# A change to a kernel

A Trainium2 kernel in raw Bass. Each change is traced through the code before it is run; then its result is given, and at the end why.

## The inputs

From the reference program:

~~~python
D_MODEL = 2048
BATCH = 1
SEQ = 256
DEPTH = 1
D_HGRN = D_MODEL // 2
HGRN_HEAD_DIM = 128
HGRN_HEADS = D_HGRN // HGRN_HEAD_DIM
D_CONV = D_MODEL - D_HGRN
D_MIX = D_HGRN + D_CONV
CONV_WIDTH = 3
CHUNK = 64
D_FF = -(-8 * D_MODEL // (3 * 256)) * 256
EPS = 1e-6
SPLIT_SIZES = (D_HGRN, D_HGRN, D_HGRN, D_HGRN, D_HGRN, D_CONV, D_CONV, D_CONV)
D_IN_PROJ = sum(SPLIT_SIZES)
SPLIT_OFFSETS = [int(o) for o in np.cumsum(SPLIT_SIZES)[:-1]]
N_HEADS_MLA = 8
Q_LORA_RANK = 512
KV_LORA_RANK = 512
QK_NOPE_DIM = 128
QK_ROPE_DIM = 64
QK_HEAD_DIM = QK_NOPE_DIM + QK_ROPE_DIM
V_HEAD_DIM = 128
MLA_WIDTH = N_HEADS_MLA * V_HEAD_DIM
N_HEADS_SB = 8
SB_HEAD_DIM = 128
SB_WIDTH = N_HEADS_SB * SB_HEAD_DIM
D_FF_2 = -(-8 * D_MODEL // (3 * 256)) * 256
D_IN = Q_LORA_RANK + KV_LORA_RANK + QK_ROPE_DIM + 3 * SB_WIDTH + 2 * D_MODEL
Q_BLOCK = 128
ROPE_THETA = 10000.0
_drawn_inputs = setup_inputs
def setup_inputs(seed=0):
    out = dict(first_inputs(seed))
    for name, value in second_inputs(seed + 1).items():
        if name != "x":
            out[name + "_2"] = value
    return out
def setup_inputs(seed=0):
    import zlib
    import numpy as np
    out = dict(_drawn_inputs(seed))
    spreads = {}
    factors = {'hgrn_norm_w': 6.934,
     'ffn_norm_w': 4.356,
     'final_norm_w': 2.677,
     'g_norm1_2': 7.138,
     'g_norm2_2': 4.209,
     'g_q_latent_2': 8.0,
     'g_kv_latent_2': 8.0,
     'g_q_head_2': 8.0,
     'g_k_head_2': 8.0}
    for name, (base, spread) in spreads.items():
        noise = np.random.default_rng([zlib.crc32(name.encode()), seed]).standard_normal(out[name].shape)
        drawn = base * np.exp(spread * noise) if base else spread * noise
        out[name] = __import__('jax').numpy.asarray(drawn.astype(out[name].dtype))
    for name, factor in factors.items():
        out[name] = (out[name] * factor).astype(out[name].dtype)
    return out
~~~

## The kernel

This version passes the check below. Parts that the changes do not touch are left out, as marked.

~~~python
import math
import concourse.bass as bass
from concourse import mybir
P = 128
T = 256
D = 2048
KT = D // P
FF = 5632
FC = FF // P // 2
HEADS = 8
EPS = 1e-6
NEG = -1.0e30
# ... lines 13 to 23 left out
COLS = [("attn", 16), ("ffn", 16), ("fin", 16), ("g1", 16), ("g2", 16), ("b_ada", 96), ("hgrn", 8),
        ("conv", 24), ("lb", 16), ("gql", 4), ("gkl", 4), ("gqn", 1), ("gkn", 1), ("gqp", 1), ("gqs", 1),
        ("gkp", 1), ("gks", 1), ("freq", 1), ("sgn", 1), ("eps", 1), ("eps2", 1), ("lnsc", 1), ("one", 1), ("zero", 1)]
CONSTS = ["ident", "ones", "trif", "trib", "strict", "sbm"]
# ... lines 28 to 32 left out
G, SPL, LA = 8, 5, 2
RLAG = 4
KNL = 5
QPL = 2
LATL = 2
# ... lines 38 to 44 stand in the diff
LEVELS = [64, 32, 16, 8, 4, 2, 1]
def offsets(parts):
    out, at = {}, 0
    for name, n in parts:
# ... lines 49 to 54 left out
def weight_order():
    o = []
    def n(w, ns, ks):
        o.append((w, "n", list(ns), list(ks)))
    def k(w, ns, ks):
        o.append((w, "k", list(ns), list(ks)))
    Q, ZF, ZB, V, G, CB, CC, CH = (8 * i for i in range(8))
    a = range(16)
    for what, j in phase1():
        if what == "f":
            k("w_in", [Q, Q + 1, Q + 2, Q + 3, ZF, ZB], a)
        elif what == "q":
            n("w_in", [Q + j, Q + j + 1], a)
        elif what == "v":
            k("w_in", range(V + j, V + j + 4), a)
        elif what == "z":
            n("w_in", [ZF + j, ZB + j], a)
        elif what == "g":
            n("w_in", [G + j, G + j + 1], a)
        elif what == "c":
# ... lines 75 to 131 left out
class Engine:
# ... lines 133 to 135 left out
    def put(self, fn, waits, sem, inc=1):
        need = {}
        for w in waits:
# ... lines 139 to 145 left out
        self.ops.append(([(s.handle, v) for s, v in need.values()], fn, sem.handle, inc))
        sem.value += inc
        return (sem, sem.value)
    def run(self, e):
        for waits, fn, sem, inc in self.ops:
            for s, v in waits:
                e.wait_ge(s, v)
            ins = fn(e)
            if inc:
                ins.then_inc(sem, inc)
class Buf:
# ... lines 157 to 160 left out
    def take(self):
        assert not self.busy
        self.busy = True
        return list(self.free)
    def drop(self, *tokens):
        self.free = list(tokens)
        self.busy = False
# ... lines 168 to 177 left out
class Operand:
    def __init__(self, hi, lo, n, both=None):
        self.hi = [hi[:, j * T:(j + 1) * T] for j in range(n)]
        self.lo = [lo[:, j * T:(j + 1) * T] for j in range(n)]
        self.both = both
        self.tok = [None] * n
def build(nc, io, names):
# ... lines 185 to 187 left out
    for g in order:
        bl = blocks_of(g)
        groups.append((g, nb, bl))
# ... lines 191 to 194 left out
    RAW = NRAW
# ... lines 196 to 200 left out
    region("raw", RAW * 8192)
# ... lines 202 to 204 left out
    region("consts", len(CONSTS) * 512)
# ... lines 206 to 209 left out
    region("cact", 8192)
# ... lines 211 to 228 left out
            raise AssertionError(("no room", self.spans, n))
    psum = [nc.psum_tensor(f"bank{i}", [P, 512], F32).__enter__()[:, :] for i in range(8)]
    M = Ring([Buf(psum[i]) for i in range(4)])
    S = [Buf(psum[4 + i]) for i in range(4)]
# ... lines 233 to 239 stand in the diff
    s_pe, s_act, s_dve, s_pool = sem("s_pe"), sem("s_act"), sem("s_dve"), sem("s_pool")
    PE, AC, DV, PO, SP = Engine(), Engine(), Engine(), Engine(), Engine()
    def pe(fn, *w, s=s_pe):
        return PE.put(fn, w, s)
    def act(fn, *w, s=s_act):
        return AC.put(fn, w, s)
    def dve(fn, *w, s=s_dve):
        return DV.put(fn, w, s)
# ... lines 248 to 250 left out
    def need_table(func):
        name = TABLES.get(func, table[0])
        if name != table[0]:
            table[0] = name
            AC.put(lambda e: e.preload_act_table_set(name), (), s_act, 0)
    def af(out, in_, func, *w, scale=1.0, bias=None, accum=None, s=s_act):
        need_table(func)
        def go(e):
            kw = {}
            if bias is not None:
                kw["bias"] = bias
            if accum is not None:
                kw["accum_out"] = accum
            return e.activation(out, in_, func, scale=scale, **kw)
        return act(go, *w, s=s)
    def tt(out, a, b, op, *w, s=s_dve):
        return dve(lambda e: e.tensor_tensor(out, a, b, op), *w, s=s)
# ... lines 268 to 273 left out
    def ptt(out, a, b, op, *w):
        return pool(lambda e: e.tensor_tensor(out, a, b, op), *w)
    def mm(e, out, st, mv, start, stop):
        return e.matmul(out, st, mv, start=start, stop=stop)
    def tr(e, out, in_, ident):
        return e.transpose(out, in_, ident)
    consts = sb(at["consts"], len(CONSTS) * P)
    cv = {n: consts[:, i * P:(i + 1) * P] for i, n in enumerate(CONSTS)}
# ... lines 282 to 287 left out
    cact = sb(at["cact"], D)
    def col(name, j=0, n=1):
        return cols[:, COL[name] + j:COL[name] + j + n]
    XO, _ = offsets([("ada", 96), ("lb", 16), ("c1", 16), ("la", 16), ("t0", 16), ("cA", 16), ("cB", 16), ("wp", 16),
                     ("gqk", 1), ("mx", 8), ("sum", 8), ("rl", 2)])
    def cx(name, j=0, n=1):
        return colx[:, XO[name] + j:XO[name] + j + n]
    def vec(ap, off, dims):
        return bass.AP(tensor=ap.tensor, offset=ap.offset + off, ap=[list(ap.ap[0])] + [list(d) for d in dims])
    def pair(off, n):
        t = sb(off, 2 * n * T, F32R)
        both = [vec(t, j * T, [[n * T, 2], [1, T]]) for j in range(n)]
# ... lines 300 to 302 left out
    A1 = Operand.__new__(Operand)
    A1.hi, A1.lo, A1.tok = A.hi, A.lo, [None] * KT
    X = sb(at["X"], KT * T)
    rawt = [sb(at["raw"] + 8192 * i, 2048) for i in range(RAW)]
    splt = [sb(at["spl"] + 1024 * G * i, 2 * G * P, F32R) for i in range(SPL)]
    Call = pair(at["C"], 22)
    def tiles(t, j, n=1):
        return t[:, j * T:(j + n) * T]
    def load(k, out, src, *w, eng=SP):
        return eng.put(lambda e: e.dma_start(out, src), w, s_ld[k], 16)
    raw_seq = []
    ada_order = [j for _, a0, b0 in ADA for j in range(a0, b0)]
    raw_free = [[] for _ in range(RAW)]
    raw_state = {"issued": 0, "done": 0}
    raw_tok = {}
    def issue_loads(most=RAW):
        while raw_state["issued"] < len(raw_seq) and raw_state["issued"] - raw_state["done"] < most:
            n = raw_state["issued"]
            what, i = raw_seq[n]
            src = io["stream"][i] if what == "w" else io["ada"][i]
            slot = n % RAW
            raw_tok[(what, i)] = (SP.put(lambda e, o=rawt[slot], s=src: e.dma_start(o, s),
                                         raw_free[slot], s_raw[slot], 16), slot)
            raw_state["issued"] += 1
    def issue_half(u, i):
# ... lines 328 to 333 stand in the diff
    spl_free = [[] for _ in range(SPL)]
    spl_tok = {}
    piece_tok = {}
    ada_tok = {}
    def ada_step(i):
        j = ada_order[i]
        t, slot = raw_tok[("a", i)]
        r = rawt[slot]
        assert cact_tok[0] is not None
        tok = dve(lambda e: e.tensor_tensor_reduce(
            out=r, in0=r, in1=cact, scale=1.0, scalar=col("b_ada", j), op0=ALU.mult, op1=ALU.add,
            accum_out=cx("ada", j)), t, cact_tok[0])
        ada_tok[j] = tok
        raw_done(tok)
    split_state = {"hi": 0, "lo": 0}
    cact_tok = [None]
    def raw_of(p):
# ... lines 351 to 356 stand in the diff
    def split_lo(p):
        r, t = raw_of(p)
        h, lo = splt[p % SPL][:, 0:G * P], splt[p % SPL][:, G * P:2 * G * P]
        spl_tok[p] = tt(lo, r, h.bitcast(F32), ALU.subtract, t, spl_tok[p], *spl_free[p % SPL], s=s_lo)
        if (p + 1) * G % 16 == 0:
            raw_done(spl_tok[p])
    active = []
    def spawn(g):
        active.append(g)
# ... lines 366 to 371 left out
    def take(buf):
        while buf.busy:
            yield
        return buf.take()
    def takes(ring):
# ... lines 377 to 379 left out
        return b, b.take()
    def lag():
        for _ in range(PELAG):
# ... lines 383 to 387 left out
    done = {}
    plan = []
    def job(opnd, evac, banks=None, k0=0, mode="w"):
        g = groups[len(plan)]
        plan.append((g, opnd, evac, banks, k0, mode))
    def split_tile(src, opnd, j, *w, scale=None, bias=None, f32=None):
        hi, lo = opnd.hi[j], opnd.lo[j]
        if bias is not None:
            th = af(hi, src, ACT.Identity, *w, bias=bias)
            opnd.tok[j] = stt(lo, src, bias, hi.bitcast(F32), ALU.add, ALU.subtract, th, *w)
        elif scale is not None:
            th = af(hi, src, ACT.Copy, *w, scale=scale)
            opnd.tok[j] = stt(lo, src, scale, hi.bitcast(F32), ALU.mult, ALU.subtract, th, *w)
        else:
            th = af(hi, src, ACT.Copy, *w)
            opnd.tok[j] = tt(lo, src, hi.bitcast(F32), ALU.subtract, th, *w)
        return opnd.tok[j]
    def rstd(out, ss, dim, *w, lnscale=None, bias=None):
        a = af(out, ss, ACT.Ln, *w, scale=1.0 / dim, bias=col("eps") if bias is None else bias)
        return a, af(out, out, ACT.Exp, a, scale=-0.5, bias=lnscale)
    def rstd_p(y, ss, dim, u, *w, lnscale=None, scale2=1.0):
        a, r = rstd(y, ss, dim, *w, lnscale=lnscale)
        b = af(u, ss, ACT.Identity, *w, scale=1.0 / dim, bias=col("eps"))
        x = ptt(u, u, y, ALU.mult, b, r)
        x = ptt(u, u, y, ALU.mult, x)
        x = pool(lambda e: e.tensor_scalar(u, u, -0.5 / scale2, 1.5, ALU.mult, ALU.add), x)
        return b, ptt(y, y, u, ALU.mult, x)
    def sums(dst, acc, bank, *w):
        def go(e):
            mm(e, bank.ap[:, 0:T], cv["ones"], acc[:, 0:T], True, False)
            return mm(e, bank.ap[:, 0:T], cv["ones"], acc[:, T:2 * T], False, True)
# ... lines 419 to 422 left out
    MIX_f0, MIX_f1 = sb(at["C"], KT * T), sb(at["C"] + 16384, KT * T)
    tmpN = Arena([at["N"], at["N"] + 6144])
    tmpL = Arena([at["L"], nc.sbuf_usable_end])
    R0 = tmpN.get(T)
# ... lines 427 to 431 left out
    acc1 = tmpL.get(2 * T)
    slb = Ring([Buf(tmpL.get(T)) for _ in range(3)])
    qs = arena.get(8 * T)
# ... lines 435 to 446 left out
    gO = Ring([Buf(arena.get(256)) for _ in range(2)])
    cU = Ring([Buf(arena.get(T + 2)) for _ in range(2)])
    cC = Ring([Buf(arena.get(T)) for _ in range(1)])
    cY = Ring([Buf(arena.get(T)) for _ in range(4)])
# ... lines 451 to 475 stand in the diff
            t = ptt(acc0, acc0, b.ap, ALU.add, a, state["x2"])
        state["x2"] = t
# ... lines 478 to 483 stand in the diff
            yield
        yield
        t = tt(acc0[:, 0:T], acc0[:, 0:T], acc0[:, T:2 * T], ALU.add, state["x2"])
        w = S[3].take()
        yield
        t = pe(lambda e: mm(e, S[3].ap[:, 0:T], cv["ones"], acc0[:, 0:T], True, True), t, done["consts"], *w)
        state["accfree"] = t
        for _ in range(RLAG):
            yield
        a, r = rstd(R0, S[3].ap[:, 0:T], D, t)
        S[3].drop(a)
        done["Rx"] = r
        yield
# ... lines 497 to 503 stand in the diff
                f = yield from until(piece_tok, (6 * j + 5) // G)
                h = af(A.hi[j], tiles(MIX_f0, j), ACT.Copy, xt[j // 2], f, scale=col("attn", j))
            if j:
# ... lines 507 to 518 stand in the diff
        e0 = tt(cx("t0", 0, 16), lb, lb, ALU.subtract, t_cols)
        e1 = af(cx("t0", 0, 16), cx("t0", 0, 16), ACT.Exp, e0)
        yield
        e2 = dve(lambda e: e.reciprocal(cx("c1", 0, 16), cx("t0", 0, 16)), e1)
        e3 = tt(cx("t0", 0, 16), cx("t0", 0, 16), cx("c1", 0, 16), ALU.mult, e2)
        yield
        e4 = tt(cx("lb", 0, 16), cx("t0", 0, 16), cx("t0", 0, 16), ALU.subtract, e3)
        yield
        e5 = af(cx("c1", 0, 16), cx("lb", 0, 16), ACT.Ln, e4, scale=-1.0, bias=col("one"))
        e6 = tsc(cx("la", 0, 16), cx("lb", 0, 16), 1e-19, None, ALU.max, None, e4)
        yield
        e7 = af(cx("la", 0, 16), cx("la", 0, 16), ACT.Ln, e6)
        e8 = tsc(cx("t0", 0, 16), cx("lb", 0, 16), 1e-19, NEG, ALU.is_lt, ALU.mult, e4)
# ... lines 532 to 539 stand in the diff
        e = af(cx("wp", 0, 16), cx("wp", 0, 16), ACT.Exp, e, scale=0.5)
        yield
        v, r = cx("t0", 0, 16), cx("cA", 0, 16)
        e1 = dve(lambda e_: e_.reciprocal(r, cx("wp", 0, 16)), e)
        e = tt(v, col("fin", 0, 16), col("fin", 0, 16), ALU.mult)
        e = tsc(v, v, EPS, None, ALU.add, None, e)
        e = tt(v, v, r, ALU.mult, e, e1)
        e = tt(v, v, cx("wp", 0, 16), ALU.add, e)
        e = tsc(cx("wp", 0, 16), v, 0.5, None, ALU.mult, None, e)
        casts()
# ... lines 550 to 566 stand in the diff
            t = af(tiles(qs, h0, 2), banks[0].ap, ACT.Silu, tok)
            banks[0].drop(t)
            qs_tok[h0] = qs_tok[h0 + 1] = t
            if h0 == 4:
                cact_tok[0] = af(cact, cact, ACT.Silu, done["c"])
            return
            yield
        return go
    def ev_v(dst, b, toks):
        def go(tok, banks):
            for i, bk in enumerate(banks):
                t = af(dst[:, i * 1024 + b * 512:i * 1024 + b * 512 + 512], bk.ap, ACT.Copy, tok, done["lvm"])
                bk.drop(t)
                toks[b] = t
                yield
        return go
    lock = Buf(None)
    def hgrn(h):
        def go(tok, banks):
            z = banks[0].ap if banks else gKK.ap
            w1 = yield from take(gz1)
            w2 = yield from take(gz2)
# ... lines 589 to 591 left out
            a = af(gz1.ap, gz1.ap, ACT.Ln, a, bias=col("one"))
            yield
            wl = yield from take(gLF)
            H, wh = yield from takes(gH)
            p1 = stt(gLF.ap, z, 0.0, gz1.ap, ALU.min, ALU.subtract, a, *wl)
# ... lines 597 to 603 left out
            wk = (yield from take(gKK)) if banks else []
# ... lines 605 to 607 left out
            for d in range(2):
                u = af(gz2.ap[:, d * T:d * T + T], gz2.ap[:, d * T:d * T + T], ACT.Ln, w,
                       scale=cx("lb", 8 * d + h), bias=col("one"))
            f = ptt(gLF.ap, gLF.ap, gz2.ap, ALU.add, p1, u)
# ... lines 612 to 617 left out
            ks = ptt(KS.ap, gKK.ap[:, 0:T], gKK.ap[:, T:2 * T], ALU.add, kk, *ws)
# ... lines 619 to 622 left out
            for i in range(2):
                o, g = Tb.ap[:, T + i * P:T + i * P + P], gLF.ap[:, i * P:i * P + P]
                c = dve(lambda e, o=o, g=g: e.tensor_tensor_scan(o, cv["ones"], g, 0.0, ALU.mult, ALU.add),
                        f2, *wt, done["consts"])
                o, g = vec(Tb.ap, i * P + P - 1, [[-1, P]]), vec(gLF.ap, T + i * P + P - 1, [[-1, P]])
                c = dve(lambda e, o=o, g=g: e.tensor_tensor_scan(o, cv["ones"], g, 0.0, ALU.mult, ALU.add),
                        f2, *wt, done["consts"])
            gLF.drop(c)
            for d in range(2):
                x = H.ap[:, d * T:d * T + T]
                t_H = stt(x, x, cx("c1", 8 * d + h), Tb.ap[:, T - d * T:2 * T - d * T], ALU.subtract, ALU.add, kk, c)
            t1 = af(Tb.ap[:, 2 * T:3 * T], Tb.ap[:, 0:T], ACT.Copy, c)
# ... lines 635 to 637 left out
            lock.take()
            yield from levels(h, Tb, t1, H, t_H, KS, ks)
        return go
    def levels(h, Tb, t_T, H, t_H, KS, t_S):
        B, q = Tb.ap, tiles(qs, h)
# ... lines 643 to 646 left out
        def exponents(i):
# ... lines 648 to 650 left out
            if m == "cross":
                af(vec(o, 0, [[P, 2], [1, P]]), vec(B, 0, [[384, 2], [1, P]]), ACT.Exp, t_T, *we)
                af(o[:, T:T + P], H.ap[:, 0:P], ACT.Exp, t_H, *we, scale=-1.0, bias=B[:, T + P - 1:T + P])
                t_k[i] = af(o[:, T + P:2 * T], H.ap[:, T + P:2 * T], ACT.Exp, t_H, *we, scale=-1.0, bias=B[:, P:P + 1])
            else:
                r = T // (2 * m)
                tt(vec(o, 0, [[m, 2], [2 * m, r], [1, m]]), vec(B, 0, [[T + m, 2], [2 * m, r], [1, m]]),
                   vec(B, m, [[T - 1, 2], [2 * m, r], [0, m]]), ALU.subtract, t_T, *we)
                d2 = tt(vec(o, T, [[m, 2], [2 * m, r], [1, m]]),
                        vec(B, T + m - 1, [[T + 1, 2], [2 * m, r], [0, m]]),
                        vec(H.ap, 0, [[T + m, 2], [2 * m, r], [1, m]]), ALU.subtract, t_T, t_H, *we)
# ... lines 662 to 671 left out
        def products(i):
            m = items[i]
            bank = bank_of(i)
            wb = []
            if i % 2 == 0:
                wb = yield from take(bank)
# ... lines 678 to 682 left out
            def go(e):
                for c in range(2):
                    qc = 1 - c if m == "cross" else c
                    x = mm(e, dst[:, c * P:(c + 1) * P], st[:, c * P:(c + 1) * P], mv[:, qc * P:(qc + 1) * P],
                           True, True)
                return x
            ps_tok[i] = pe(go, t_q[i], t_S if m == "diag" else None, *wb)
# ... lines 690 to 693 left out
        def gather(i):
# ... lines 695 to 699 left out
            for x in range(i // 2 * 2, i + 1):
                m = items[x]
                s3 = bank.ap[:, (x % 2) * T:(x % 2) * T + T].rearrange("p (a b) -> p a b", a=2)
                dst = vec(ST.ap, 0, [[384, 2], [1, P]])
                if m == "cross":
                    sc["first"] = af(vec(ST.ap, P, [[P, 2], [1, P]]), s3, ACT.Copy, ps_tok[i], *w_st)
                    reads.append(sc["first"])
                elif m == 64:
                    sc["st"] = af(dst, s3, ACT.Copy, ps_tok[i], *w_st)
                else:
                    mk = vec(lvm, (7 if m == "diag" else LEVELS.index(m)) * P, [[0, 2], [1, P]])
# ... lines 711 to 730 left out
        wb = yield from take(S[3])
        b = h // 4
        def pv(e):
            for i in range(2):
                x = mm(e, S[3].ap[:, 0:T], Vh[:, i * 1024 + h * P:i * 1024 + h * P + P], ST.ap[:, i * T:i * T + T],
                       i == 0, i == 1)
            return x
        t = pe(pv, st_tok, first, Vh_tok[b], *wb)
# ... lines 739 to 741 left out
        a = af(sq.ap, S[3].ap[:, 0:T], ACT.Square, t, *w)
        yield
        yield
        t2 = pe(lambda e: mm(e, S[3].ap[:, T:2 * T], cv["ones"], sq.ap, True, True), a)
# ... lines 746 to 750 left out
        y = stt(tiles(MIX_f1, h), S[3].ap[:, 0:T], col("hgrn", h), sq.ap, ALU.mult, ALU.mult, r)
# ... lines 752 to 755 left out
        y = tt(b.ap, tiles(MIX_f1, h), tiles(MIX_f0, h), ALU.mult, y, g, *w)
# ... lines 757 to 759 left out
        MIX.tok[h] = tt(MIX.lo[h], b.ap, MIX.hi[h].bitcast(F32), ALU.subtract, th)
        b.drop(MIX.tok[h])
    def ev_gate(j):
        def go(tok, banks):
            t = af(tiles(MIX_f0, j, 2), banks[0].ap, ACT.Copy, tok, done["xfree"])
            banks[0].drop(t)
            done[("g", j)] = t
            if j == 6:
                yield
                for i in (0, 4):
                    t = af(tiles(MIX_f0, i, 4), tiles(MIX_f0, i, 4), ACT.Silu, t)
                    for k in range(4):
                        done[("G", i + k)] = t
            return
            yield
        return go
    def ev_conv(j):
        def go(tok, banks):
            bk = banks[0]
            C, w = yield from takes(cC)
            a = af(C.ap, bk.ap[:, 0:T], ACT.Copy, tok, *w)
            U, w = yield from takes(cU)
            ws = []
            if ("edge", id(U)) not in done:
                done[("edge", id(U))] = 1
                for c in (0, T + 1):
                    ws.append(dve(lambda e, c=c: e.memset(U.ap[:, c:c + 1], 0.0)))
            yield
            m = tt(U.ap[:, 1:T + 1], C.ap, bk.ap[:, T:2 * T], ALU.mult, a, *w)
            bk.drop(m)
            C.drop(m)
            Y, w = yield from takes(cY)
            yield
            x = tsc(Y.ap, U.ap[:, 0:T], col("conv", j), None, ALU.mult, None, m, *ws, *w)
            x = stt(Y.ap, U.ap[:, 1:T + 1], col("conv", 8 + j), Y.ap, ALU.mult, ALU.add, x)
            yield
            x = stt(Y.ap, U.ap[:, 2:T + 2], col("conv", 16 + j), Y.ap, ALU.mult, ALU.add, x)
            U.drop(x)
            done[("Y", j)] = (Y, x)
        return go
    def ev_convb(j):
        def go(tok, banks):
            bk = banks[0]
            for i in range(2):
                Y, x = yield from until(done, ("Y", j + i))
                m = tt(Y.ap, Y.ap, bk.ap[:, i * T:i * T + T], ALU.mult, x, tok)
                if i == 1:
                    bk.drop(m)
                yield
                Y.drop(split_tile(Y.ap, MIX, 8 + j + i, m, done["xfree"]))
        return go
    xr = {}
    def ev_out_a(j):
        def go(tok, banks):
            if j == 0:
                pass
            while "xr" not in done:
                yield
            t = tt(tiles(A_f0, j, 2), banks[0].ap, tiles(A_f1, j, 2), ALU.add, tok, done["xr"][j // 4],
                   done["w_in_end"])
            banks[0].drop(t)
            done[("XA", j)] = t
            return
            yield
        return go
    def reload_x():
        end = done["w_in_end"]
        done["xr"] = [load(4 + i, tiles(A_f1, 4 * i, 4), io["x"][:, 4 * i * T:(4 * i + 4) * T], end, eng=AC)
                      for i in range(4)]
    state = {"X": [None] * KT}
    def square_acc(j, tok, which, scale_cols=None):
        acc = (acc0, acc1)[which]
        b, w = yield from takes(sqr)
        if scale_cols is None:
            a = af(b.ap, tiles(X, j, 2), ACT.Square, tok, *w)
        else:
            for i in range(2):
                a = af(b.ap[:, i * T:i * T + T], tiles(X, j + i), ACT.Square, tok, *w, scale=scale_cols(j + i))
# ... lines 838 to 840 left out
        elif j < 14:
            t = ptt(acc, acc, b.ap, ALU.add, a, state[("acc", which)])
# ... lines 843 to 846 left out
    def ev_out_b(j):
        def go(tok, banks):
            x = tt(tiles(X, j, 2), banks[0].ap, tiles(A_f0, j, 2), ALU.add, tok, done[("XA", j)])
            banks[0].drop(x)
            state["X"][j] = state["X"][j + 1] = x
            yield
            for i in range(2):
                split_tile(tiles(X, j + i), A, j + i, x, scale=col("ffn", j + i))
                if i == 0:
                    yield
            yield from square_acc(j, x, 0)
            if j == 14:
                yield
                yield
                yield from norm_r(0, R0, D, "R0")
        return go
    def norm_r(which, out, dim, key, lag=1):
        w = yield from take(S[3])
        t = sums(None, (acc0, acc1)[which], S[3], state[("acc", which)], *w)
# ... lines 866 to 868 left out
        done[key] = r
# ... lines 870 to 872 left out
        def go(tok, banks):
            if len(banks) == 6:
                gens = [gu_one(i, post, opnd, tok, banks[2 * i].ap[:, 0:T], banks[2 * i + 1].ap[:, 0:T],
                               [banks[2 * i], banks[2 * i + 1]]) for i in range(3)]
                for g in gens:
                    yield from g
            else:
                yield from gu_one(j, post, opnd, tok, banks[0].ap[:, 0:T], banks[0].ap[:, T:2 * T], [banks[0]])
        return go
    def gu_one(j, post, opnd, tok, g, u, banks):
        s, w = yield from takes(slb)
        if post:
            r = yield from until(done, "R0")
            G, wg = yield from takes(gub)
            m = tt(G.ap.rearrange("p (a t) -> p a t", a=2), banks[0].ap.rearrange("p (a t) -> p a t", a=2),
                   vec(R0, 0, [[0, 2], [1, T]]), ALU.mult, tok, r, *wg)
# ... lines 889 to 902 left out
    def ev_gu2(j, post, opnd):
        sh = {}
        def tile(i):
            def go(tok, banks):
# ... lines 907 to 911 left out
                a = af(o, bk.ap[:, T:2 * T], ACT.Copy, tok, *w)
# ... lines 913 to 918 left out
                if post:
                    r = yield from until(done, "R0")
                    v = G.ap.rearrange("p (a t) -> p a t", a=2)
                    x = tt(v, v, vec(R0, 0, [[0, 2], [1, T]]), ALU.mult, x, g, r)
# ... lines 923 to 932 left out
    def add_x(j, half, gate, *w):
        if gate is None:
            x = tt(tiles(X, j), half, tiles(X, j), ALU.add, *w)
        else:
            x = stt(tiles(X, j), half, cx("ada", gate + j), tiles(X, j), ALU.mult, ALU.add, *w, *adas(gate + j, 1))
# ... lines 938 to 941 left out
            def go(tok, banks):
                x = add_x(j + i, banks[0].ap[:, 0:T], gate, tok, state["X"][j + i])
                x = add_x(j + i, banks[0].ap[:, T:2 * T], gate, x)
                banks[0].drop(x)
                yield
                if i == 1 and c == 1:
                    yield from after(j, x)
            return go
        return tile
    def ev_last(gate, which, scale_cols, fin, x1=None):
        def tile(i):
            def go(tok, banks):
# ... lines 954 to 963 left out
                if scale_cols:
                    a = af(sq, tiles(X, j), ACT.Square, x, *w, scale=scale_cols(j))
                else:
                    a = af(sq, tiles(X, j), ACT.Square, x, *w)
                o = S[3].ap[:, 0:T]
                if i == 0:
                    need_table(ACT.Ln)
                    w = yield from take(S[3])
                    acc = (acc0, acc1)[which]
                    yield
                    yield
                    def go_(e):
                        mm(e, o, cv["ones"], acc[:, 0:T], True, False)
                        mm(e, o, cv["ones"], acc[:, T:2 * T], False, False)
                        return mm(e, o, cv["ones"], sq, False, False)
                    t = pe(go_, a, state[("acc", which)], *w)
                    state[("accfree", which)] = [t]
                    b.drop(t)
                    done[("begun", which)] = 1
# ... lines 983 to 989 stand in the diff
        return tile
    def adas(j, n):
        return [ada_tok[i] for i in range(j, j + n)]
    def between(j, x):
        yield from square_acc(j, x, 1, lambda t: cx("wp", t))
        yield from square_acc(j, x, 0)
        if j == 12:
            c = stt(cx("cA", 0, 16), cx("ada", 16, 16), 1.0, col("g1", 0, 16), ALU.add, ALU.mult, *adas(16, 16))
            done["cA"] = tt(cx("cA", 0, 16), cx("cA", 0, 16), col("fin", 0, 16), ALU.mult, c)
    def between_end(t):
        a, m = rstd(R1, S[3].ap[:, 0:T], D, t, bias=col("eps2"))
# ... lines 1001 to 1003 left out
        for _ in range(4):
            yield
        yield from norm_r(0, R0, D, "R1")
        for _ in range(4):
            yield
        r = done["R1"]
        for j2 in range(KT):
            t = stt(tiles(X, j2), tiles(X, j2), col("fin", j2), R0, ALU.mult, ALU.mult, r, *[A.tok[j2]])
# ... lines 1012 to 1015 left out
    def make_h(cname, sh, R, *w):
        w = [x for y in w for x in (y if isinstance(y, list) else [y])]
        pend = []
        for j in range(KT):
            b = tmps.next()
            wt = b.take()
            m = stt(b.ap, tiles(X, j), cx(cname, j), R, ALU.mult, ALU.mult, *w, *wt, state["X"][j], *state["afree"])
            hi = af(A.hi[j], b.ap, ACT.Identity, m, *state["afree"], bias=cx("ada", sh + j))
            pend.append((j, b, m, hi))
# ... lines 1025 to 1029 left out
    def fin_h(p, sh):
        j, b, m, hi = p
        A.tok[j] = stt(A.lo[j], b.ap, cx("ada", sh + j), A.hi[j].bitcast(F32), ALU.add, ALU.subtract, hi, m)
# ... lines 1033 to 1037 left out
    LAT = Operand(ar2.get(8 * T, F32R), ar2.get(8 * T, F32R), 8)
# ... lines 1039 to 1061 left out
    def rope_tables():
# ... lines 1063 to 1065 left out
        t_p = load(8, pi_, io["pos"].partition_broadcast(P), w, eng=AC)
        a = dve(lambda e: e.tensor_copy(pf, pi_), t_p)
        a = tsc(ang, pf, col("freq"), None, ALU.mult, None, a)
        a = tsc(nn, ang, 1.0 / (2 * math.pi), 12582912.0, ALU.mult, ALU.add, a)
        a = tsc(nn, nn, 12582912.0, None, ALU.subtract, None, a)
# ... lines 1071 to 1087 left out
        for C_, S_, g0, g1 in ((COSQ, SINQ, "gqp", "gqs"), (COSK, SINK, "gkp", "gks")):
            tsc(C_, pf, col(g0), None, ALU.mult, None, c)
            t = tsc(S_, ang, col("sgn"), col(g1), ALU.mult, ALU.mult, s)
        done["rope"] = t
        tt(cx("gqk"), col("gqn"), col("gkn"), ALU.mult)
        done["ropefree"] = t
    def casts():
        dve(lambda e: e.tensor_copy(identb, cv["ident"]), done["consts"])
        a = tsc(maska, cv["trib"], -NEG, NEG, ALU.mult, ALU.add)
        b = tsc(maskt, cv["trib"], -NEG, None, ALU.mult, None)
        done["bf"] = b
    lat_parts = {0: [], 1: []}
    def ev_lat(which, j0):
        def go(tok, banks):
# ... lines 1102 to 1107 left out
            for i0 in range(0, len(views), step):
                part = []
                for i in range(i0, i0 + step):
                    n = j0 + i
                    b, w = yield from takes(tmps2)
                    a = af(b.ap[:, 0:T], views[i], ACT.Square, tok, *w)
                    a = af(LAT.hi[4 * which + n], views[i], ACT.Copy, tok, scale=col(g, n))
                    part.append((i, n, b))
                for i, n, b in part:
                    hi, lo = LAT.hi[4 * which + n], LAT.lo[4 * which + n]
                    t = stt(lo, views[i], col(g, n), hi.bitcast(F32), ALU.mult, ALU.subtract, a)
                    LAT.tok[4 * which + n] = t
                banks[i0 if step == 1 else 0].drop(t)
                for i, n, b in part:
                    sq = b.ap[:, 0:T]
                    if n == 0:
                        wa = yield from take(accb)
# ... lines 1125 to 1130 left out
            if j0 + len(views) == 4:
                for _ in range(LATL):
                    yield
                w = yield from take(S[3])
                p = pe(lambda e: mm(e, S[3].ap[:, 0:T], cv["ones"], acc, True, True), state[("lacc", which)], *w)
# ... lines 1136 to 1140 left out
                if which == 1:
                    yield
                    w = yield from take(S[3])
                    def tp(e):
                        for i in range(2):
                            x = tr(e, S[3].ap[:, i * P:(i + 1) * P], RL[:, T + i * P:T + (i + 1) * P], cv["ident"])
# ... lines 1147 to 1149 left out
                    c = dve(lambda e: e.tensor_copy(rlc, vec(S[3].ap, 0, [[P, 2]])), p)
# ... lines 1151 to 1158 left out
    def swap_copy(out, src, *w):
        for i in range(4):
            o, s = 32 * i, 32 * (i ^ 1)
            a = af(out[o:o + 32, :], src[s:s + 32, :], ACT.Copy, *w)
# ... lines 1163 to 1167 left out
    def ev_kpe(tok, banks):
        bk = banks[0]
        w = yield from take(bPR)
        a = af(bPR.ap, bk.ap[:, 0:T], ACT.Copy, tok, *w)
        w = yield from take(bQP)
        b = swap_copy(bQP.ap, bk.ap[:, 0:T], tok, *w)
        bk.drop(b)
        q = af(sqk, bPR.ap, ACT.Square, a)
# ... lines 1176 to 1183 left out
        def go(tok, banks):
            bk = banks[0]
            r = yield from until(done, ("RL", 0))
            w = yield from take(bQN)
            w.append((yield from until(done, "x1")))
            m = tt(bQN.ap.rearrange("p (a t) -> p a t", a=2), bk.ap.rearrange("p (a t) -> p a t", a=2),
                   vec(RL, 0, [[0, 2], [1, T]]), ALU.mult, tok, r, *w)
            bk.drop(m)
            done[("qn", hp)] = m
# ... lines 1193 to 1213 left out
            def go(e):
                for i in range(2):
                    x = mm(e, S[3].ap[:, i * T:i * T + T], cv["ones"], SQ.ap[:, i * T:i * T + T], True, True)
                return x
# ... lines 1218 to 1252 left out
            def go(e):
                for i in range(2):
                    x = mm(e, S[3].ap[:, i * T:i * T + T], cv["ones"], SQ.ap[:, i * T:i * T + T], True, True)
                return x
# ... lines 1257 to 1330 left out
        YA.tok[h] = tt(YA.lo[h], bk.ap[:, 0:T], YA.hi[h].bitcast(F32), ALU.subtract, hi)
# ... lines 1332 to 1334 left out
        def go(tok, banks):
            r = yield from until(done, "rlc")
            if b:
                yield from until(done, ("ya", 3))
            for i, bk in enumerate(banks):
                t = af(Vm[:, i * 512:i * 512 + 512], bk.ap, ACT.Copy, tok, r, *vm_users, scale=rlc[:, i:i + 1])
                bk.drop(t)
            done[("Vm", b)] = t
        return go
    def ev_vs(b):
        def go(tok, banks):
            if b:
                yield from until(done, ("yb", 3))
            for i, bk in enumerate(banks):
                t = af(Vs[:, i * 512:i * 512 + 512], bk.ap, ACT.Copy, tok, *vs_users)
                bk.drop(t)
            done[("Vs", b)] = t
            return
            yield
# ... lines 1354 to 1419 left out
        def go(tok, banks):
            t = af(tiles(GA, j, 2), banks[0].ap, ACT.Copy, tok, done["latfree"])
            banks[0].drop(t)
            done[("ga", j)] = t
            if j == 14:
                for h in range(8):
                    yield from until(done, ("ya", h))
                for i in range(0, 16, 4):
                    t = af(tiles(GA, i, 4), tiles(GA, i, 4), ACT.Sigmoid, done[("ga", i)], done[("ga", i + 2)])
                    done[("sa", i)] = done[("sa", i + 2)] = t
            return
            yield
        return go
    def ev_mla(j):
        def go(tok, banks):
            s = yield from until(done, ("sa", j))
            m = tt(tiles(GA, j, 2), tiles(GA, j, 2), banks[0].ap, ALU.mult, tok, s)
            banks[0].drop(m)
            done[("ma", j)] = m
        return go
    def ev_gb(j):
        def go(tok, banks):
            if g2a.bufs[0].ap is None:
                for h in range(8):
                    yield from until(done, ("yb", h))
                g2a.bufs[0].ap, g2a.bufs[1].ap = bQN.ap, bKN.ap
                for b, o in zip(g2a.bufs, (bQN, bKN)):
                    b.free = o.free
            G, w = yield from takes(g2a)
            t = af(G.ap, banks[0].ap, ACT.Sigmoid, tok, *w)
            banks[0].drop(t)
            done[("gb", j)] = (G, t)
        return go
    def ev_sbp(j):
        def go(tok, banks):
            G, t = yield from until(done, ("gb", j))
            m = tt(G.ap, G.ap, banks[0].ap, ALU.mult, tok, t)
            banks[0].drop(m)
            yield
            m = tt(G.ap, G.ap, tiles(GA, j, 2), ALU.add, m, done[("ma", j)])
            yield
            for i in range(2):
                a = split_tile(G.ap[:, i * T:i * T + T], MRG, j + i, m, done["mla_end"])
            G.drop(a)
        return go
    def ev_out2(j):
        def go(tok, banks):
            yield from until(done, "x1")
            for i in range(2):
                x = stt(tiles(X, j + i), banks[0].ap[:, i * T:i * T + T], cx("ada", 32 + j + i), tiles(X, j + i),
                        ALU.mult, ALU.add, tok, state["X"][j + i], *adas(32 + j, 2))
            banks[0].drop(x)
            state["X"][j] = state["X"][j + 1] = x
            yield
            yield from square_acc(j, x, 0)
            if j == 12:
                done["cB"] = stt(cx("cB", 0, 16), cx("ada", 64, 16), 1.0, col("g2", 0, 16), ALU.add, ALU.mult,
                                 *adas(64, 16))
        return go
    def out2_end(t):
        a, r = rstd(R0, S[3].ap[:, 0:T], D, t, *state["rfree"])
        S[3].drop(a)
        yield from make_h("cB", 48, R0, r, done["cB"], adas(48, 16))
    def store(j, x, n=2):
        SP.put(lambda e: e.dma_start(io["out"][:, j * T:(j + n) * T], tiles(X, j, n)), [x], s_out, 16)
        return
        yield
    for what, j in phase1():
        if what == "f":
            job(A1, ev_first, banks="first")
        elif what == "q":
            job(A, ev_q(j))
        elif what == "v":
# ... lines 1493 to 1503 left out
    for c in range(2):
        for j in range(FC):
            job(A, ev_gu2(j, True, Call), mode="t")
        n_gu1.append(len(plan))
# ... lines 1508 to 1512 left out
        n_c.append(len(plan))
    job(A, ev_lats, banks="first")
# ... lines 1515 to 1522 left out
    for o, s0 in ((LQ, 0), (LK, 4)):
        o.hi, o.lo = LAT.hi[s0:s0 + 4], LAT.lo[s0:s0 + 4]
# ... lines 1525 to 1529 left out
    LQ.tok, LK.tok = TokView(LAT.tok, 0), TokView(LAT.tok, 4)
# ... lines 1531 to 1556 left out
    for c in range(2):
# ... lines 1558 to 1561 left out
        n_gu2.append(len(plan))
# ... lines 1563 to 1567 left out
        n_c2.append(len(plan))
# ... lines 1569 to 1595 left out
    for n, (g, opnd, evac, banks, k0, mode) in enumerate(plan):
        (w, kind, ns, ks), b0, bl = g
        for i, (w_, k, nt) in enumerate(bl):
            work[(b0 + i) // 4].append((n, i, k, nt))
# ... lines 1600 to 1602 left out
        g, opnd, evac, banks, k0, mode = plan[n]
# ... lines 1604 to 1606 left out
    def pump(ready, n, why):
# ... lines 1608 to 1613 left out
        if k:
            pumped.append((n, why, k))
    def banks_for(n):
# ... lines 1617 to 1619 left out
        for b in bs:
            w += b.take()
        return bs, w
    def main_blocks(c):
        items = work[c]
        p = 4 * c // G
        slot = splt[p % SPL]
        x = 0
        while x < len(items):
# ... lines 1629 to 1635 left out
            bs, wb = jobs[n]
            pos_ = ((b0 + i) % G) * P
            kk = ks.index(k)
            start, stop = kk == 0, kk == len(ks) - 1
# ... lines 1640 to 1646 stand in the diff
                wh, wl = slot[:, pos_:pos_ + 512], slot[:, G * P + pos_:G * P + pos_ + 512]
                def go(e, hi=hi, lo=lo, wh=wh, wl=wl, bs=bs, start=start, stop=stop):
                    for c in range(2):
                        o = bs[c].ap
                        a, b = hi[:, c * P:(c + 1) * P], lo[:, c * P:(c + 1) * P]
                        mm(e, o, a, wh, start, False)
                        mm(e, o, a, wl, False, False)
                        x_ = mm(e, o, b, wh, False, stop)
                    return x_
                x += 4
                last = i + 4 == len(bl)
            else:
# ... lines 1659 to 1661 left out
                if mode == "t":
                    def go(e, hi=hi, both=opnd.both[kt], wh=wh, wl=wl, o=o, o2=bs[ni].ap, start=start, stop=stop):
                        if stop:
                            mm(e, o, wl, hi, False, False)
                            return mm(e, o2, wh, both, False, True)
                        mm(e, o2, wh, both, start, False)
                        return mm(e, o, wl, hi, False, False)
                else:
                    def go(e, hi=hi, lo=lo, wh=wh, wl=wl, o=o, start=start, stop=stop):
                        mm(e, o, wh, hi, start, False)
                        mm(e, o, wh, lo, False, False)
                        return mm(e, o, wl, hi, False, stop)
# ... lines 1674 to 1676 left out
            tok = PE.put(go, waits, s_mm, 1 if ends else 0)
            if last:
                finished.append((n, tok, [bs[ni]] if mode in "ts" else bs, ni if mode in "ts" else None))
# ... lines 1680 to 1683 left out
        for _ in range(n):
# ... lines 1685 to 1695 left out
    for i, u in enumerate(pick):
        ada_at.setdefault(u, []).append(i)
    for u in range(NU):
        for i in ada_at.get(u, []):
            raw_seq.append(("a", i))
        raw_seq.append(("w", u))
    assert len(raw_seq) == NU + 96
    state["rfree"] = []
# ... lines 1704 to 1717 stand in the diff
    spawn(later(others(), OTH))
    for c in range(nb // 4):
        evacuate()
        tick()
        if 4 * c % G == 0:
            v = 4 * c // G + LA
            if (v + HA) * G < nb:
                split_hi(v + HA)
            if v * G < nb:
                split_lo(v)
                issue_loads()
                if (v + 1) * G % 16 == 0:
                    for i in ada_at.get((v + 1) * G // 16, []):
                        ada_step(i)
                        issue_loads()
# ... lines 1733 to 1745 left out
    with nc.Block() as block:
# ... lines 1747 to 1754 left out
        def _(e):
            AC.run(e)
# ... lines 1757 to 1776 left out
def kernel(**inputs):
# ... lines 1778 to 1782 left out
    stream = np.empty((len(order), P, P), np.float32)
    tiled = {n: m.reshape(m.shape[0] // P, P, m.shape[1] // P, P) for n, m in mats.items()}
    for i, (w, k, n) in enumerate(order):
        stream[i] = tiled[w][k, :, n, :]
    stream = np.ascontiguousarray(stream.reshape(-1, 16, P, P).transpose(0, 2, 1, 3)).reshape(-1, P, 2048)
# ... lines 1788 to 1799 left out
    one = np.ones((P, 1), np.float32)
    parts = {"attn": cols(inputs["attn_norm_w"]), "ffn": cols(inputs["ffn_norm_w"]),
# ... lines 1802 to 1813 left out
    con = {"ident": r == c, "ones": r >= 0 * c, "trif": r <= c, "trib": r >= c, "strict": r > c, "sbm": r < c}
    consts = np.ascontiguousarray(np.concatenate([con[n].astype(np.float32) for n in CONSTS], axis=1))
# ... lines 1816 to 1818 left out
    arrays = {"in_stream": stream, "in_ada": ada, "in_x": x, "in_cols": colarr, "in_consts": consts,
# ... lines 1820 to 1822 left out
    io = {k[3:]: nc.dram_tensor(k, a.shape, mybir.dt.from_np(a.dtype), kind="ExternalInput").ap()
          for k, a in arrays.items()}
    io["out"] = nc.dram_tensor("out", (P, KT * T), F32, kind="ExternalOutput").ap()
    build(nc, io, None)
# ... lines 1827 to 1829 left out
~~~

## The check

Each version is built for the chip and then run in the instruction-level simulator with its race detector on. The run must end, and the outputs must be finite and agree with the reference within bounds. A version can fail by a data race, a semaphore race, a deadlock, NaN or inf, wrong values, a read of memory that it has not written, or a refusal by the build. The simulator fills memory that was never written with NaN and refuses most reads of bytes that still belong to an earlier tile.

## Change 1, to the kernel above

~~~diff
--- before.py
+++ after.py
@@ -38,7 +38,13 @@
 MH = 3
 MHM = 1
 OTH = 14
-X0 = 3
+W0 = 0
+W1 = 0
+W2 = 6
+RN = 4
+H0L = 2
+OTH2 = 20
+X0 = 2
 NRAW = 3
 ADA_AT = [(90, 206, 56), (254, 298, 24), (324, 350, 16)]
 HA = 1
@@ -233,7 +239,7 @@
     def sem(name):
         return Sem(nc.semaphore(name).__enter__())
     s_raw = [sem(f"s_raw{i}") for i in range(RAW)]
-    s_ld = [sem(f"s_ld{i}") for i in range(20)]
+    s_ld = [sem(f"s_ld{i}") for i in range(24)]
     s_out = sem("s_out")
     s_hi, s_lo = sem("s_hi"), sem("s_lo")
     s_mm = sem("s_mm")
@@ -328,6 +334,7 @@
         c = slice(1024 * i, 1024 * i + 1024)
         raw_tok[("w", u, i)] = (load(8 + 2 * u + i, rawt[u][:, c], io["stream"][u][:, c]), u)
         raw_state["issued"] = u + 1
+    quarter = [None, None]
     def raw_done(*tokens):
         raw_free[raw_state["done"] % RAW] = list(tokens)
         raw_state["done"] += 1
@@ -351,6 +358,11 @@
         u, o = p * G // 16, p * G % 16
         t, slot = raw_tok[("w", u, o // 8) if u < 2 else ("w", u)]
         return rawt[slot][:, o * P:(o + G) * P], t
+    def split_first(i):
+        r, hl = rawt[0][:, 512 * i:512 * i + 512], splt[0]
+        h = af(hl[:, 512 * i:512 * i + 512], r, ACT.Copy, quarter[i], s=s_hi)
+        lo = hl[:, 1024 + 512 * i:1536 + 512 * i]
+        quarter[i] = tt(lo, r, hl[:, 512 * i:512 * i + 512].bitcast(F32), ALU.subtract, h, s=s_lo)
     def split_hi(p):
         r, t = raw_of(p)
         spl_tok[p] = af(splt[p % SPL][:, 0:G * P], r, ACT.Copy, t, *spl_free[p % SPL], s=s_hi)
@@ -451,25 +463,40 @@
     mixt = Ring([Buf(arena.get(T)) for _ in range(1)])
     lvm = arena.get(8 * P, U8, 1)
     t_x = {}
+    def load_x(i):
+        t_x[2 * i] = t_x[2 * i + 1] = load(12 + i, tiles(MIX_f0, 2 * i, 2), io["x"][:, 2 * i * T:(2 * i + 2) * T])
+    def keep_warm(n, *w):
+        wb = S[1].take()
+        def go(e):
+            for _ in range(n):
+                x = mm(e, S[1].ap[:, 0:P], acc1[:, 0:P], acc1[:, 0:P], True, True)
+            return x
+        S[1].drop(pe(go, *wb, *w))
     def startup():
         done["cols"] = load(0, cols, io["cols"])
-        for i in range(8):
-            t_x[i] = load(12 + i, tiles(MIX_f0, 2 * i, 2), io["x"][:, 2 * i * T:(2 * i + 2) * T])
-            if i < 4:
-                issue_half(i // 2, i % 2)
-            elif i % 2:
-                issue_loads(min(i // 2 + 1, RAW))
-        done["consts"] = load(1, consts, io["consts"])
+        for j in range(2):
+            t_x[j] = load(20 + j, tiles(MIX_f0, j), io["x"][:, j * T:(j + 1) * T])
+            c = slice(512 * j, 512 * j + 512)
+            quarter[j] = load(22 + j, rawt[0][:, c], io["stream"][0][:, c])
+        issue_half(0, 1)
+        load_x(1)
+        issue_half(1, 0)
+        issue_half(1, 1)
+        load_x(2)
+        issue_loads(RAW)
+        load_x(3)
+        if W0:
+            keep_warm(W0, dve(lambda e: e.memset(acc1, 0.0)))
         z = dve(lambda e: e.memset(cx("t0", 0, 1), 0.0))
         af(cx("t0", 1, 1), cx("t0", 0, 1), ACT.Exp, z)
     def x_parts(j):
-        x, c, t = tiles(MIX_f0, j), col("attn", j), t_x[j // 2]
+        x, c, t = tiles(MIX_f0, j), col("attn", j), t_x[j]
         th = af(A.hi[j], x, ACT.Copy, t, done["cols"], scale=c)
         A1.tok[j] = stt(A.lo[j], x, c, A.hi[j].bitcast(F32), ALU.mult, ALU.subtract, th)
     def x_squares(i):
         b = sqr.next()
         w = b.take()
-        a = af(b.ap, tiles(MIX_f0, 2 * i, 2), ACT.Square, t_x[i], *w)
+        a = af(b.ap, tiles(MIX_f0, 2 * i, 2), ACT.Square, t_x[2 * i], t_x[2 * i + 1], *w)
         if i == 0:
             t = pool(lambda e, o=acc0, i=b.ap: e.tensor_copy(o, i), a)
         else:
@@ -478,6 +505,10 @@
         b.drop(t)
     def norm_x():
         for j in range(X0, KT):
+            if j == 6:
+                load_x(6)
+                load_x(7)
+                done["consts"] = load(1, consts, io["consts"])
             x_parts(j)
             if j % 2:
                 x_squares(j // 2)
@@ -497,7 +528,7 @@
         xt = []
         for j in range(0, KT, 2):
             x = tiles(MIX_f0, j, 2).rearrange("p (a t) -> p a t", a=2)
-            xt.append(ptt(x, x, vec(R0, 0, [[0, 2], [1, T]]), ALU.mult, r, t_x[j // 2], A1.tok[j + 1]))
+            xt.append(ptt(x, x, vec(R0, 0, [[0, 2], [1, T]]), ALU.mult, r, t_x[j], t_x[j + 1], A1.tok[j + 1]))
         th = None
         for j in range(KT + 1):
             if j < KT:
@@ -507,12 +538,12 @@
                 A.tok[j - 1] = stt(A.lo[j - 1], tiles(MIX_f0, j - 1), col("attn", j - 1), A.hi[j - 1].bitcast(F32),
                                    ALU.mult, ALU.subtract, th)
             th = h
-            yield
+            if j >= RN or j % 2:
+                yield
         done["xfree"] = A.tok[KT - 1]
     def others():
         t_lvm = load(2, Vh[:, 0:8 * P], io["lvm"], eng=AC)
         done["lvm"] = pool(lambda e: e.tensor_copy(lvm, Vh[:, 0:8 * P]), t_lvm)
-        done["c"] = load(3, cact, io["c"].partition_broadcast(P), eng=AC)
         t_cols = done["cols"]
         yield
         lb = col("lb", 0, 16)
@@ -532,8 +563,9 @@
         yield
         e9 = tt(cx("la", 0, 16), cx("la", 0, 16), cx("t0", 0, 16), ALU.add, e7, e8)
         done["lbc"] = (e5, e9)
-        yield
-        yield
+        for _ in range(OTH2):
+            yield
+        done["c"] = load(3, cact, io["c"].partition_broadcast(P), eng=AC)
         e = tt(cx("wp", 0, 16), col("fin", 0, 16), col("fin", 0, 16), ALU.mult)
         yield
         e = af(cx("wp", 0, 16), cx("wp", 0, 16), ACT.Ln, e, bias=col("eps"))
@@ -550,17 +582,19 @@
     def ev_first(tok, banks):
         r = yield from until(done, "Rx")
         w = yield from take(gKK)
+        for i in range(4):
+            t = tt(tiles(qs, i), banks[i].ap[:, 0:T], R0, ALU.mult, tok, r)
+            banks[i].drop(t)
         for d in range(2):
             b = banks[4 + d]
             z = tt(gKK.ap[:, d * T:d * T + T], b.ap[:, 0:T], R0, ALU.mult, tok, r, *w)
             b.drop(z)
-        for i in range(4):
-            t = tt(tiles(qs, i), banks[i].ap[:, 0:T], R0, ALU.mult, tok, r)
-            banks[i].drop(t)
         yield
         t = af(tiles(qs, 0, 4), tiles(qs, 0, 4), ACT.Silu, t)
         for i in range(4):
             qs_tok[i] = t
+        for _ in range(H0L):
+            yield
         yield from hgrn(0)(z, None)
     def ev_q(h0):
         def go(tok, banks):
@@ -983,7 +1017,11 @@
                     return
                 yield from until(done, ("begun", which))
                 del done[("begun", which)]
+                if W1:
+                    keep_warm(W1)
                 t = pe(lambda e: mm(e, o, cv["ones"], sq, False, True), a)
+                if W2:
+                    keep_warm(W2)
                 b.drop(t)
                 yield from fin(t)
             return go
@@ -1640,7 +1678,7 @@
             kt = k - k0
             ot = opnd.tok[kt]
             assert ot is not None, (n, k)
-            waits = [spl_tok[p], ot] + (wb if i == 0 else [])
+            waits = [quarter[0] if c == 0 else spl_tok[p], ot] + (wb if i == 0 else [])
             hi, lo = opnd.hi[kt], opnd.lo[kt]
             if mode == "a":
                 assert i % 4 == 0 and pos_ % 512 == 0
@@ -1704,14 +1742,18 @@
     state["afree"] = []
     startup()
     x_parts(0)
-    for p in range(LA + HA):
+    split_first(0)
+    x_parts(1)
+    split_first(1)
+    spl_tok[0] = quarter[1]
+    x_squares(0)
+    for p in range(1, LA + HA):
         split_hi(p)
         if p < LA:
             split_lo(p)
             issue_loads()
-        if p == 0:
-            x_parts(1)
-            x_squares(0)
+    load_x(4)
+    load_x(5)
     for j in range(2, X0):
         x_parts(j)
     spawn(norm_x())
~~~

### Trace

1. The diff in order.
- Constants: W0=0, W1=0, W2=6, RN=4, H0L=2, OTH2=20, and X0 goes from 3 to 2.
- `s_ld` grows from 20 to 24 semaphores.
- `quarter` holds two tokens. `split_first(i)` splits 512 columns of raw slot 0 into split slot 0.
- `load_x`, `keep_warm` (bank S[1], operand `acc1`) and a reordered `startup`.
- `t_x` is now indexed per tile, 0 to 15.
- `norm_x` issues x loads 6 and 7 and the consts load at j == 6.
- The A conversion yields less for j < 4.
- The load of `c` moves behind 20 yields.
- `ev_first` evacuates q before z and then waits two yields.
- `ev_last` calls `keep_warm(W2)`.
- `main_blocks` waits `quarter[0]` at c == 0.
- The prologue is rewritten and issues x loads 4 and 5.

2. Load semaphores. x loads use 12+i, so 12 to 19; the new loads use 20, 21 (x tiles) and 22, 23 (weight quarters), with 23 the last of 24. `issue_half(0,1)` uses 9, and `issue_half(1,0)` and `(1,1)` use 10 and 11. Index 8 was formerly `issue_half(0,0)` and is now left to `rope_tables` alone. Each startup semaphore thus carries one DMA, which the Trainium skill's rule on in-flight DMAs sharing a semaphore asks for. No intermediate count is ambiguous.

3. Raw bookkeeping. Is `issued` still right? `issue_half(0,1)` sets it to 1 and the two for unit 1 set 2. `issue_loads(RAW)` with RAW=3 issues n=2 into slot 2. Then `split_lo(1)` satisfies (1+1)*8 % 16 == 0, so `raw_done` frees slot 0, and `issue_loads` places n=3 in slot 0 behind `spl_tok[1]`. Readers of slot 0 are the two `split_first` ACT copies, their DVE subtracts, and piece 1. Every subtract waits its ACT copy, and the piece-1 subtract is last on the same `s_lo` count, so its value covers them all.

4. Missing key. `raw_tok[("w",0,0)]` is never set; does anything read it? `raw_of(0)` would, but the prologue loop is now `range(1, 3)`. p=1 gives o=8, key ("w",0,1); p=2 gives u=1, o=0, key ("w",1,0). The main loop begins with v=2: `split_hi(3)` and `split_lo(2)`. Piece 0 is never looked up.

5. Split slot 0. Its high half is columns 0..1023 and its low half 1024..2047. `split_first(0)` writes 0:512 and 1024:1536; `split_first(1)` writes 512:1024 and 1536:2048. At c=0 the blocks have pos_ 0, 128, 256, 384, reading up to 512 and 1024+512, all of quarter 0. At c=1 the wait is `spl_tok[0] = quarter[1]`, covering pos_ 512..1023. `quarter[i]` is first the DMA token, then the DVE token after the high copy. Before `main_blocks(0)` it is the latter, and the subtract waited `h`, so both halves are written. This closes.

6. x tiles. `x_parts(0)` reads `t_x[0]` and `x_parts(1)` `t_x[1]`; `x_squares(0)` waits both. `range(2, X0)` is empty. `norm_x` then goes j=2..15, one yield each. Tiles 2..7 come from `load_x(1..3)` in startup, tiles 8..11 from `load_x(4)` and `(5)` before `spawn(norm_x())`, and tiles 12..15 at j == 6. So every key exists before its use.

7. Does X0=2 trip `assert ot is not None`? The first job has six blocks per k. With `tick()` before `main_blocks`, c=0 has j=2 done and c has j=2+c. c=1 needs k=1; c=3 reaches block 15, k=2, while j=5 is done; c=23 needs k=15, done at c=13. There is margin everywhere.

8. SP queue deadlock? `load_x(4)` sits behind n=3, which waits `split_lo(1)` on DVE. That needs only loads issued earlier. At c=4 `load_x(6)`, `load_x(7)` and consts follow n=4, waiting `split_lo(3)`, issued at c=2. Ahead of it on DVE are x parts up to tile 4, whose loads came earlier. No cycle appears. `done["consts"]` exists after j == 6, ahead of the ones matmul after j=15 and of `casts()`, which starts after OTH=14 ticks.

9. The `c` load. `ev_q(4)` reads `done["c"]` directly. `others` waits 14 ticks, some seven yields, then 20: about 41 ticks. The first job takes 24 steps, and the next full-A jobs also need the norm and conversion. A q job of two n takes 32 blocks, 8 steps. A finish of q4 before tick 41 looks unlikely, but the order in `phase1()` is left out. The ada list starts at 90, and its assertion on `cact_tok` lies far later. The `wp` and `casts` results, also delayed, are consumed in much later stages.

10. `ev_first`. Both loops wait `tok` and r; the last `t` before Silu is still the i=3 product, and `z` is the d=1 product. `w` goes only to the gKK writes. Two more yields delay `hgrn(0)`, which already holds gKK, while the next z job needs about eight steps. The tokens are intact.

11. A conversion. With RN=4, j=0 and j=2 do not yield, j=1 and j=3 do. Each A.hi write still waits `piece_tok` at (6j+5)//8, so the first job's reads stay ordered. Only pacing changes.

12. `keep_warm(6)` after the last S[3] matmul. Output is S[1] columns 0:128; the operands are fp32 [128,128], legal for TensorE. S[3]'s group is closed with stop=True and is another bank. S[1].take() asserts not busy: the attention and score users of S have drained before a down or out projection ends. Waits are S[1]'s free tokens, and its drop passes the new PE token on.

13. Who wrote `acc1`? `between` fills it by `square_acc(j, x, 1, ...)`, and the opening S[3] matmul waits `state[("acc", which)]` on the same engine; with which=1 that orders the read. `out2_end` appears to use accumulator 0, where acc1 still holds old bytes, or bytes of a later arena if its space is reused; that aliasing is left out. The bytes have been written, and S[1]'s result is never read. A later writer of acc1 would need a wait past this read: `accfree` names the earlier matmul. Printed writers of acc1 run only in `between`, before; later stages wait later PE tokens.

14. The riskiest new access is the `acc1` read in `keep_warm`, closed for the first stage by the earlier PE wait on `state[("acc", which)]`. The remaining doubts are acc1's aliasing in the second call and the tick margin for `done["c"]`. Nothing printed fails, so a pass is forecast.

Verdict before the run: it passes the check (chance of passing: 77 in 100).

### Result

The version read memory that it had not written, or went out of bounds.

~~~text
RuntimeError: Attempt to read data for sbuf tensor t34_82 (id: 39) accessed memory that's potentially conflicting with
  - t75_123 (line 225, 
~~~

## Trying a fix

The message says that a read through SBUF tensor t34_82 (id 39) touches memory conflicting with t75_123; "line 225" belongs to t75_123, and the rest is cut. The change adds one SBUF operand read this late: `keep_warm(W2)` in `ev_last`, whose matmuls read `acc1[:, 0:P]` twice. `acc1` is `tmpL.get(2 * T)`, space at `at["L"]`. t34_82 is thus likely `acc1`, and t75_123 a later tensor over the same bytes, made in left-out lines. Step 13 saw the possible reuse but excused it because the bytes are written; ownership is what is refused. A repair can supply an operand that is loaded and still owned at every `ev_last` that calls `keep_warm`. `cv["ones"]` is read by the matmul immediately before each call. `keep_warm(W1)` has the same slip; `W0`, at startup, may keep its memset `acc1`.

~~~diff
--- before.py
+++ after.py
@@ -466,9 +466,9 @@
     def load_x(i):
         t_x[2 * i] = t_x[2 * i + 1] = load(12 + i, tiles(MIX_f0, 2 * i, 2), io["x"][:, 2 * i * T:(2 * i + 2) * T])
-    def keep_warm(n, *w):
+    def keep_warm(n, src, *w):
         wb = S[1].take()
         def go(e):
             for _ in range(n):
-                x = mm(e, S[1].ap[:, 0:P], acc1[:, 0:P], acc1[:, 0:P], True, True)
+                x = mm(e, S[1].ap[:, 0:P], src, src, True, True)
             return x
         S[1].drop(pe(go, *wb, *w))
@@ -487,5 +487,5 @@
         load_x(3)
         if W0:
-            keep_warm(W0, dve(lambda e: e.memset(acc1, 0.0)))
+            keep_warm(W0, acc1[:, 0:P], dve(lambda e: e.memset(acc1, 0.0)))
         z = dve(lambda e: e.memset(cx("t0", 0, 1), 0.0))
         af(cx("t0", 1, 1), cx("t0", 0, 1), ACT.Exp, z)
@@ -1019,8 +1019,8 @@
                 del done[("begun", which)]
                 if W1:
-                    keep_warm(W1)
+                    keep_warm(W1, cv["ones"])
                 t = pe(lambda e: mm(e, o, cv["ones"], sq, False, True), a)
                 if W2:
-                    keep_warm(W2)
+                    keep_warm(W2, cv["ones"])
                 b.drop(t)
                 yield from fin(t)
~~~

`cv["ones"]` is a [128, 128] slice of `consts`, which has its own region and one load, and earlier matmuls on the same engine have already read it. The six extra matmuls therefore read loaded, owned bytes, and their number and output stay as they were. No space or semaphore count moves. The remaining risk is a fault hidden so far: bank S[1] in use at a later `ev_last`, or the tick margins after the first stage. The first fault should go, so a pass is likely. Chance of passing: 86 in 100.

The patched version passed the check.

The run confirms that the late `acc1` read set off the refusal; which tensor took its bytes rests on left-out lines. The patch removes the bad read. Since no printed line reads the dummy product, it probably changes no output and only quiets the check; the patched version was not run on a chip. It gives up nothing of the change. With W0=0 and W1=0 those two edits never executed, so they are not proven.

## Why change 1 failed

The deciding rule is the checker's: it refuses a read of bytes held by another tile. Before the change no dummy matmul read `acc1`.

A chip would probably give the same outputs (not run). No printed line reads the product in S[1]. The Trainium skill's PSUM page says that `first_mm` clears bits and overwrites, so only the checker appears to object.

The trace in hindsight. Step 13 went wrong. It named "bytes of a later arena if its space is reused", then let the read pass because "The bytes have been written" and the result is never read. The step held the cause and applied the wrong test.

The printed code showed the warning: `acc1 = tmpL.get(2 * T)` is temporary space, and `acc = (acc0, acc1)[which]` selects by the caller's `which` while `keep_warm` does not. The lines that place the later tensor are left out, so the collision itself could not be computed.

Step 9 also miscounts: the printed `others` has six yields before the twenty, giving about 40 ticks with OTH=14, not some seven and 41. Its doubt about `done["c"]` is no fault: the patched version keeps that delay. Two harmless slips stand beside it: step 2 counts semaphore 12 among the x loads, though `load_x(0)` is never called, and step 8 starts `casts()` after 14 ticks, though only `others` starts then and `casts()` runs at about tick 42. Step 14's "Nothing printed fails" rested on step 13.

To carry over. When a helper of dummy matmuls is called from several stages, check that its operand's SBUF bytes still belong to that tensor at every call. A discarded result does not excuse a read of reused scratch under this check.
